# A change to a kernel

A Trainium2 kernel in raw Bass. Each change is traced through the code before it is run; then its result is given, and at the end why.

## The inputs

From the reference program:

~~~python
D_MODEL = 2048
BATCH = 1
SEQ = 256
DEPTH = 1
N_HEADS = 16
Q_LORA_RANK = 512
KV_LORA_RANK = 512
QK_NOPE_DIM = 128
QK_ROPE_DIM = 64
V_HEAD_DIM = 128
ROPE_THETA = 10000.0
ATTN_WIDTH = N_HEADS * V_HEAD_DIM
Q_BLOCK = 128
POOL_WIDTH = D_MODEL // 2
POOL_WINDOWS = (2, 4, 8, 16)
POOL_GROUPS = len(POOL_WINDOWS)
POOL_GROUP_DIM = POOL_WIDTH // POOL_GROUPS
N_MEM = 256
MEM_HEADS = 4
MEM_HEAD_DIM = D_MODEL // MEM_HEADS
D_FF = 5632
CONV_WIDTH = 3
EPS = 1e-6
IN_SIZES = (Q_LORA_RANK, KV_LORA_RANK, QK_ROPE_DIM, POOL_WIDTH, D_MODEL, D_MODEL)
D_IN = Q_LORA_RANK + KV_LORA_RANK + QK_ROPE_DIM + POOL_WIDTH + 2 * D_MODEL
kernel_name = "hybrid_mla_pool_memxattn_convffn"
_drawn_inputs = setup_inputs
def setup_inputs(seed: int = 0) -> dict:
    key = jax.random.key(seed)
    ks = iter(jax.random.split(key, 40))
    L = DEPTH
    def w(shape, fan_in):
        return jax.random.normal(next(ks), shape, jnp.float32) * fan_in ** -0.5
    def gain(shape):
        return 1.0 + 0.05 * jax.random.normal(next(ks), shape, jnp.float32)
    x = jax.random.normal(next(ks), (BATCH, SEQ, D_MODEL), jnp.float32)
    mem = jax.random.normal(next(ks), (BATCH, N_MEM, D_MODEL), jnp.float32)
    offset = jax.random.randint(next(ks), (BATCH, 1), 0, 4096, jnp.int32)
    positions = (offset + jnp.arange(SEQ, dtype=jnp.int32)[None, :]).astype(jnp.int32)
    return {
        "x": x,
        "mem": mem,
        "positions": positions,
        "g_mix_pre": gain((L, D_MODEL)),
        "w_in": w((L, D_MODEL, D_IN), D_MODEL),
        "g_q_a": gain((L, Q_LORA_RANK)),
        "w_q_b": w((L, Q_LORA_RANK, N_HEADS * (QK_NOPE_DIM + QK_ROPE_DIM)), Q_LORA_RANK),
        "g_kv_a": gain((L, KV_LORA_RANK)),
        "w_kv_b": w((L, KV_LORA_RANK, N_HEADS * (QK_NOPE_DIM + V_HEAD_DIM)), KV_LORA_RANK),
        "w_attn_br": w((L, ATTN_WIDTH, D_MODEL), ATTN_WIDTH),
        "w_pool_grp": w((L, POOL_GROUPS, POOL_GROUP_DIM, POOL_GROUP_DIM), POOL_GROUP_DIM),
        "pool_scale": gain((L, POOL_WIDTH)),
        "w_pool_br": w((L, POOL_WIDTH, D_MODEL), POOL_WIDTH),
        "w_mix_out": w((L, D_MODEL, D_MODEL), D_MODEL),
        "g_mix_post": gain((L, D_MODEL)),
        "g_mem_pre": gain((L, D_MODEL)),
        "g_mem_kv": gain((L, D_MODEL)),
        "w_mem_q": w((L, D_MODEL, D_MODEL), D_MODEL),
        "w_mem_kv": w((L, D_MODEL, 2 * D_MODEL), D_MODEL),
        "w_mem_o": w((L, D_MODEL, D_MODEL), D_MODEL),
        "g_mem_post": gain((L, D_MODEL)),
        "g_ffn_pre": gain((L, D_MODEL)),
        "w_ffn_in": w((L, D_MODEL, 2 * D_FF), D_MODEL),
        "conv_w": w((L, CONV_WIDTH, 2 * D_FF), CONV_WIDTH),
        "conv_b": 0.01 * jax.random.normal(next(ks), (L, 2 * D_FF), jnp.float32),
        "w_ffn_out": w((L, D_FF, D_MODEL), D_FF),
        "g_ffn_post": gain((L, D_MODEL)),
    }
def setup_inputs(seed=0):
    import zlib
    import numpy as np
    out = dict(_drawn_inputs(seed))
    spreads = {}
    factors = {'g_q_a': 7.245, 'g_kv_a': 4.976, 'conv_b': 7.934, 'pool_scale': 7.794}
    for name, (base, spread) in spreads.items():
        noise = np.random.default_rng([zlib.crc32(name.encode()), seed]).standard_normal(out[name].shape)
        drawn = base * np.exp(spread * noise) if base else spread * noise
        out[name] = __import__('jax').numpy.asarray(drawn.astype(out[name].dtype))
    for name, factor in factors.items():
        out[name] = (out[name] * factor).astype(out[name].dtype)
    return out
~~~

## The kernel

This version passes the check below. Parts that the changes do not touch are left out, as marked.

~~~python
from contextlib import ExitStack
import numpy as np
import concourse.bass as bass
from concourse import mybir
ALU = mybir.AluOpType
ACT = mybir.ActivationFunctionType
AX = mybir.AxisListType
F32 = mybir.dt.float32
F32R = mybir.dt.float32r
I32 = mybir.dt.int32
P = 128
NEG = -1.0e30
# ... lines 13 to 15 left out
RAW_SLOTS = 4
AHEAD = 4
CHUNK_IN = 64
WARM_UP = 12
# ... lines 20 to 23 left out
def hybrid_layer(nc, a, out, x3_spill):
    S, D = a["x"].shape[1:]
    TT = S // P
    KD = D // P
# ... lines 28 to 36 left out
    NC = 512
# ... lines 38 to 44 left out
    MSCALE = float(MHD ** -0.5)
    V_LAT = 0
# ... lines 47 to 56 left out
    V_FIN = V_MO + ND * 8
# ... lines 58 to 84 left out
    T_X, T_Q, T_C, T_D, T_Y, T_O = 0, 8, 10, 12, 16, 20
# ... lines 86 to 111 left out
    def sb_two(scope, name, shape):
        with nc.sbuf_tensor(name + "_words", shape, F32R) as words:
            pass
        return sb(scope, name, shape), words
    def sem(name):
        return ctx.enter_context(nc.semaphore(name))
    raw = sb(ctx, "raw", [P, RAW_SLOTS, 2, 2 * NC])
    whi = sb(ctx, "whi", [P, AHEAD, 2 * NC], F32R)
    wlo = sb(ctx, "wlo", [P, AHEAD, 2 * NC], F32R)
    ident = sb(ctx, "ident", [P, P])
    gmix = sb(ctx, "gmix", [P, KD])
# ... lines 123 to 131 left out
    actA = sb(life_a, "actA", [P, 2, KD, S], F32R)
    mixmem = ExitStack()
    actB = sb(mixmem, "actB", [P, 2, KD, S], F32R)
    bufX, bufX_words = sb_two(mixmem, "bufX", [P, TT, D])
# ... lines 136 to 225 left out
                     for t in (asum, asum_words))
    ones = cu[:, 0, 0:P]
    rdiag = cu[:, 1, :].rearrange("p (t s) -> p t s", t=TT)
    k_half = [gp_sb[:, b, :].rearrange("p (h s) -> p h s", h=2) for b in range(TT)]
    mq_sb = kch[:, :, :]
    mk_hi, mk_lo = (t[:, :].rearrange("p (d s) -> p d s", s=S) for t in (kvh, kvl))
    mv_hi, mv_lo = (t[:, :].rearrange("p (b n) -> p b n", n=NC) for t in (kvh, kvl))
    psum = ctx.enter_context(nc.psum_tensor("bank", [P, 8, 512], F32))
    bank = [psum[:, i, :] for i in range(8)]
    acc = bank[0:2]
    tr = bank[2:4]
    sc = bank[4:6]
    at = bank[6:8]
    four = bank[2:4] + bank[6:8]
# ... lines 240 to 246 stand in the diff
    t_filled, t_hi, t_out = sem("t_filled"), sem("t_hi"), sem("t_out")
    at_filled, at_out = sem("at_filled"), sem("at_out")
    x_in = [sem(f"x_in{q}") for q in range(ND)]
    gm_in, g_in, c_in, pos_in = sem("gm_in"), sem("g_in"), sem("c_in"), sem("pos_in")
    ident_ok, consts_ok, pm_ok, pm_step = sem("ident_ok"), sem("consts_ok"), sem("pm_ok"), sem("pm_step")
    part_zero = sem("part_zero")
    sq_done, sum_done, var_done, std_done, rstd_done = (sem(n) for n in (
        "sq_done", "sum_done", "var_done", "std_done", "rstd_done"))
    rope_step, trig_ok, abs_ok, rope_ok, ang_ok = (sem(n) for n in (
        "rope_step", "trig_ok", "abs_ok", "rope_ok", "ang_ok"))
    z_ok, q_filled, q_copied_out, q_sum, k_filled, k_copied_out, k_sum = (sem(n) for n in (
        "z_ok", "q_filled", "q_copied_out", "q_sum", "k_filled", "k_copied_out", "k_sum"))
    s_filled, s_max, s_nmax, s_exp, s_rsum, s_norm = (sem(n) for n in (
        "s_filled", "s_max", "s_nmax", "s_exp", "s_rsum", "s_norm"))
    mp_ok, kpe_zero, kpe_copied = sem("mp_ok"), sem("kpe_zero"), sem("kpe_copied")
    mrg_mul, mrg_ok = sem("mrg_mul"), sem("mrg_ok")
    mem_ok, keys_filled, keys_copied, keys_sum = (sem(n) for n in (
        "mem_ok", "keys_filled", "keys_copied", "keys_sum"))
    mem_in, x_again, gpost_in = sem("mem_in"), sem("x_again"), sem("gpost_in")
    y_gained, res_done = sem("y_gained"), sem("res_done")
    m_filled, m_max, m_nmax, m_exp, m_rsum, m_norm = (sem(n) for n in (
        "m_filled", "m_max", "m_nmax", "m_exp", "m_rsum", "m_norm"))
    mpT_filled, mpT_hi, mpT_out = sem("mpT_filled"), sem("mpT_hi"), sem("mpT_out")
    mq_hi, kv_hi, kv_lo = sem("mq_hi"), sem("kv_hi"), sem("kv_lo")
    spill, x3_in, stored = sem("spill"), sem("x3_in"), sem("stored")
    ga_filled, conv_step, gconv, uconv, gelu_ok, f_mul, f_hi, f_lo = (sem(n) for n in (
        "ga_filled", "conv_step", "gconv", "uconv", "gelu_ok", "f_mul", "f_hi", "f_lo"))
    half_out, sum_step, rdiag_ok, r_filled, r_out = (sem(n) for n in (
        "half_out", "sum_step", "rdiag_ok", "r_filled", "r_out"))
    b_loaded = [sem(f"b_loaded{h}") for h in range(2 * RAW_SLOTS)]
    f_added, xs_step, xs_full, xs_hi, xs_lo, q_copied, y_step = (sem(n) for n in (
# ... lines 278 to 284 left out
    def filled(f):
        return f + 1 if isinstance(f, int) and f < T_Y else f + 1 - 4
# ... lines 287 to 292 left out
    def f32(ap):
        return ap.bitcast(F32)
    def kpe_halves(v):
        both = whi[:, v % AHEAD, 0:8 * ROPE].rearrange("p (k n) -> p k n", n=2 * ROPE)
        src = raw[:, (v // 2) % RAW_SLOTS, v % 2, 0:4 * ROPE].rearrange("p (k n) -> p k n", n=ROPE)
# ... lines 298 to 322 left out
        elif u[2] in BRINGS:
# ... lines 324 to 344 left out
        def load(c, cs, src, n, kts=4):
# ... lines 346 to 445 left out
    def _(pool):
# ... lines 447 to 463 left out
        for g, w in enumerate(WINDOWS):
            for pm, queries in ((pm0, S), (pm1, P)):
# ... lines 466 to 473 left out
                pool.tensor_tensor(pm[:, g, 0:P], pm[:, g, 0:P], ident[:, :], ALU.subtract).then_inc(pm_ok, 1)
# ... lines 475 to 481 left out
        with pool.Fori(0, ND) as i:
            for t in range(TT):
                pool.wait_ge(acc_out[t], U_ATT + 4 * i + 3)
                ya = bufY[:, t, bass.ds(i * NC, NC)]
                pool.tensor_tensor(ya, ya, gp_sb[:, t, :], ALU.mult).then_inc(mp_ok, 1)
        def post(n, y, gain, k, cols=ND):
            pool.wait_ge(gpost_in, 16 * (k + 1))
            for j in range(cols):
                for t in range(TT):
                    pool.wait_ge(sq_done, SQ[n] + 2 * j + t + 1)
                    ya = y[:, t, j * NC:(j + 1) * NC]
                    pool.tensor_tensor(ya, ya, gain[:, j * NC:(j + 1) * NC], ALU.mult).then_inc(y_gained, 1)
# ... lines 494 to 497 left out
    def _(pe):
        def half(t, vs, lhs, kts, n, u, first, last, to=acc):
            s = vs % AHEAD
            if first and to[t] is acc[t] and not (isinstance(u, int) and u == 0):
                pe.wait_ge(acc_out[t], u)
            for kk, k in enumerate(kts):
                hi, lo = lhs(0, k)[:, t * P:(t + 1) * P], lhs(1, k)[:, t * P:(t + 1) * P]
                wh, wl = whi[:, s, kk * n:(kk + 1) * n], wlo[:, s, kk * n:(kk + 1) * n]
                f, l = first and kk == 0, last and kk == len(kts) - 1
                pe.matmul(to[t][:, 0:n], hi, wh, start=f, stop=False)
                pe.matmul(to[t][:, 0:n], hi, wl, start=False, stop=False)
                mm = pe.matmul(to[t][:, 0:n], lo, wh, start=False, stop=l)
            return mm
        def unit(v, vs, lhs, kts, n, u, first, last, to=acc):
            pe.wait_ge(lo_done, v + 1)
            mm = half(0, vs, lhs, kts, n, u, first, last, to)
            if last:
                mm.then_inc(acc0_ready, 1)
            half(1, vs, lhs, kts, n, u, first, last, to).then_inc(w_used, 1)
        def lhsA(part_, k):
            return actA[:, part_, k, :]
        def lhsB(part_, k):
            return actB[:, part_, k, :]
        def t_wait(f):
            if not (isinstance(f, int) and f < 2):
                pe.wait_ge(t_out, f - 1)
        def turn(dst, words):
            return pe.transpose(dst.bitcast(F32R), words, ident_r[:, :])
        def t_fill(f, fs, src, k, banks=tr):
            if banks is tr:
                t_wait(f)
            elif fs >= 4:
                pe.wait_ge(t_out, f - 3)
            for j in range(2):
                for t in range(TT):
                    o = j * S + t * P
                    mm = turn(banks[fs % len(banks)][:, o:o + P], src[:, t, (k + j) * P:(k + j + 1) * P])
            mm.then_inc(t_filled, 1)
        def at_wait(f):
            if not (isinstance(f, int) and f < 2):
                pe.wait_ge(at_out, f - 1)
        pe.wait_ge(ident_ok, 1)
        def keep_warm(times):
            for _ in range(times):
                pe.transpose(sc[0][:, 0:P], ident[:, :], ident[:, :])
        keep_warm(WARM_UP)
        pe.wait_ge(gm_in, 16)
# ... lines 545 to 571 stand in the diff
        mm.then_inc(w_used, 1)
        x_fill(2)
        x_fill(3)
        pe.wait_ge(hi_done, V_LAT + 2)
        pe.wait_ge(t_out, T_X + 2)
        for part_ in range(2):
            for t in range(TT):
                products(acc[t], t, V_LAT + 1, lhsA, (2, 3), part_, whi)
        pe.wait_ge(lo_done, V_LAT + 2)
        for t in range(TT):
            mm = products(acc[t], t, V_LAT + 1, lhsA, (2, 3), 0, wlo)
        mm.then_inc(w_used, 1)
        for v in range(16):
            if 1 < v < 8:
                pe.wait_ge(t_out, T_X + v + 1)
            if v > 1:
                unit(V_LAT + v, v, lhsA, (2 * (v % 8), 2 * (v % 8) + 1), NC, U_LAT + v // 8, v % 8 == 0, v % 8 == 7)
            if 0 < v < 5:
                x_fill(v + 3)
# ... lines 591 to 599 left out
        for v in range(16):
            unit(V_POOLIN + v, v, lhsA, (2 * (v % 8), 2 * (v % 8) + 1), NC, U_POOLIN + v // 8, v % 8 == 0, v % 8 == 7)
# ... lines 602 to 604 left out
        def pooled(f):
# ... lines 606 to 612 left out
            mm.then_inc(t_filled, 1)
        pe.wait_ge(pm_ok, 8)
        def kpe_unit(v):
# ... lines 616 to 619 left out
            for kk in range(4):
                both = whi[:, s, kk * 2 * ROPE:(kk + 1) * 2 * ROPE]
                for h in range(2):
                    mm = pe.matmul(acc[0][:, 0:S], both, actA[:, h, 4 * v + kk, :],
                                   start=(v == 0 and kk == 0 and h == 0), stop=(v == 3 and kk == 3 and h == 1))
# ... lines 625 to 641 left out
        for g in range(4):
            pe.wait_ge(lo_done, V_GRP + g + 1)
            pe.wait_ge(t_out, T_D + g + 1)
# ... lines 645 to 659 left out
        with pe.Fori(0, ND // 2) as i:
            for m in range(2):
                for k in range(4):
                    if m == 0:
                        pe.wait_ge(t_out, T_Y + k + 1)
# ... lines 665 to 687 left out
        def pair_job(i, m, k):
# ... lines 689 to 713 left out
            if k == 4:
# ... lines 715 to 723 left out
                mm.then_inc(t_filled, 1)
        with pe.Fori(0, NQ) as i:
            v, u = V_ATT + 24 * i, U_ATT + 4 * i
            for k in range(24):
                if k < 2:
                    if k == 0:
                        pe.wait_ge(t_out, T_O + 2 * i)
# ... lines 731 to 759 left out
        def ya_column(n, job):
            for k in range(8):
                if isinstance(n, int) and n == 0 and k == 6:
                    pe.wait_ge(t_out, T_O + 8)
                unit(V_YA + 8 * n + k, k, lhs_o, (2 * k, 2 * k + 1), NC, U_YA + n, k == 0, k == 7)
                job(k)
        pe.wait_ge(t_out, T_O + 7)
# ... lines 767 to 769 left out
        for k in range(8):
            if k < 6 and k % 2 == 0:
                pe.wait_ge(t_out, T_MRG + k + 2)
            if k == 6:
                pe.wait_ge(t_out, T_MRG + 8)
# ... lines 775 to 807 left out
        pe.wait_ge(t_out, T_MEM + 8)
# ... lines 809 to 817 left out
        def mem_head(n):
            def job(k):
# ... lines 820 to 846 left out
                if k in (5, 6):
# ... lines 848 to 858 left out
                    mm.then_inc(t_filled, 1)
            return job
        pe.wait_ge(t_out, T_X2 + 8)
# ... lines 862 to 864 left out
        pe.wait_ge(t_out, T_MOUT + 6)
        for k in range(8):
            if k == 6:
                mem_head(ND - 1)(6)
            if k >= 6:
                pe.wait_ge(t_out, T_MOUT + k + 1)
# ... lines 871 to 875 left out
        def x3_fill(f):
            j, t = X3_ORDER[f]
            pe.wait_ge(res_done, x3_at(j, t))
            if f >= 4:
                pe.wait_ge(t_out, T_X3 + f - 3)
            for i in range(4):
                mm = turn(four[f % 4][:, i * P:(i + 1) * P], bufX_words[:, t, (4 * j + i) * P:(4 * j + i + 1) * P])
            mm.then_inc(t_filled, 1)
# ... lines 884 to 921 left out
        def ffn_turn(i, first):
            for k in range(4 if first else 0, 16):
                v, kts = V_FIN + k, (2 * k, 2 * k + 1)
                if first and k == 4:
                    pe.wait_ge(t_out, T_X3 + 6)
                    pe.wait_ge(hi_done, v + 1)
# ... lines 928 to 934 left out
                elif first and k == 6:
                    pe.wait_ge(t_hi, 2 * (T_X3 + 7) + 2)
# ... lines 937 to 940 left out
                    pe.wait_ge(t_out, T_X3 + 8)
# ... lines 942 to 958 left out
        for t in range(TT):
            for k in range(4):
                f, v, kts = T_X3 + 2 * t + k // 2, V_FIN + k, (2 * k, 2 * k + 1)
                if (t, k) == (1, 0):
                    pe.wait_ge(t_hi, 2 * f + 2)
                    products(gate[1], 1, v, lhsA, kts, 0, whi, True)
                    products(gate[1], 1, v, lhsA, kts, 0, wlo)
                    pe.wait_ge(t_out, f + 1)
                    mm = products(gate[1], 1, v, lhsA, kts, 1, whi)
                elif (t, k) == (0, 3):
                    pe.wait_ge(hi_done, v + 1)
# ... lines 970 to 973 left out
                else:
                    if k % 2 == 0:
                        pe.wait_ge(t_out, f + 1)
# ... lines 977 to 995 left out
        def plain(n, t, opens, closes):
            p, kp, c = FOUT[n]
            dst = bank[((B11, B12), (B21, B22))[t][c]]
            for kk in range(2):
                hi, lo = (gT[:, h, 2 * kp + kk, t * P:(t + 1) * P] for h in range(2))
                mm = split3(dst, hi, lo, V_FOUT + n, kk, opens and kk == 0, closes and kk == 1)
            return mm
        def formed(n, opens, closes):
            p, g, f = FOUT[n]
            dst = bank[{"w11": Q1, "w21": B11, "w22": B12, "f7": B21, "f4": Q5, "f6": Q6, "f5": Q7}[f]]
            for kk in range(2):
                if f == "w11":
                    hi, lo = (gT[:, h, 4 * g + kk, 0:P] for h in range(2))
                elif f == "w21":
                    hi, lo = (gT[:, h, 4 * g + 2 + kk, 0:P] for h in range(2))
                elif f == "f7":
                    hi, lo = (gT[:, h, 4 * g + 2 + kk, P:S] for h in range(2))
                else:
                    x = XS[{"f4": 0, "f6": 1, "f5": 2, "w22": 3}[f]]
                    hi, lo = (x[:, h, 2 * g + kk, :] for h in range(2))
                mm = split3(dst, hi, lo, V_FOUT + n, kk, opens and kk == 0, closes and kk == 1)
# ... lines 1017 to 1023 left out
        def fout(p, to):
# ... lines 1025 to 1027 left out
            for n in range(START[p], to):
# ... lines 1029 to 1046 left out
                else:
                    for t, b in enumerate(banks_of(n)):
# ... lines 1049 to 1051 left out
        pe.wait_ge(gconv, 2 * NF)
        fout(0, START[1])
        fout(1, NU - 4)
        for n in range(NU - 4, NU):
            pe.wait_ge(lo_done, V_FOUT + n + 1)
            mm = plain(n, 0, False, n == NU - 1)
        mm.then_inc(acc0_ready, 1)
        for n in range(NU - 4, NU):
            mm = plain(n, 1, False, n == NU - 1)
        mm.then_inc(w_used, 4)
    @block.scalar
    def _(act):
        def hi(v, vs):
            if isinstance(v, int) and v >= N_UNITS:
# ... lines 1066 to 1073 stand in the diff
                act.wait_ge(w_used, v - AHEAD + 1)
            if isinstance(v, int) and V_KPE <= v < V_GRP:
                his, _, src = kpe_halves(v)
                act.activation(his, src, ACT.Copy).then_inc(hi_done, 1)
                return
            w = width(v)
            act.activation(whi[:, vs % AHEAD, 0:w], raw[:, c, vs % 2, 0:w], ACT.Copy).then_inc(hi_done, 1)
        def hi_at(base, i, per, k):
            ks = base + k + AHEAD
            c = (ks // 2) % RAW_SLOTS
            if isinstance(i, int):
                v = ks + per * i
                if v < N_UNITS:
                    hi(v, v)
# ... lines 1088 to 1091 left out
            act.activation(whi[:, ks % AHEAD, 0:w], raw[:, c, ks % 2, 0:w], ACT.Copy).then_inc(hi_done, 1)
        def evac(u, v, dst, n=None, width=NC, func=ACT.Copy, src=acc):
            if n is not None:
                act.wait_ge(rstd_done, normed(n))
            for t in range(TT):
# ... lines 1097 to 1100 left out
                scale = 1.0 if n is None else rstd[:, n, t:t + 1]
                act.activation(dst[t], src[t][:, 0:width], func, scale=scale).then_inc(acc_out[t], 1)
        def square(n, k, src, dst=None, squares=sc[0][:, :]):
# ... lines 1104 to 1111 left out
        def square_of(n, t):
            act.wait_ge(sq_done, SQ[n] + 6 + t)
            act.activation(sc[0][:, :], acc[t][:, :], ACT.Square,
# ... lines 1115 to 1118 left out
        def t_split(f, fs, dst, scale=None, ready=None, banks=tr, gains=gcol):
            if ready is None:
                act.wait_ge(t_filled, filled(f))
            else:
                act.wait_ge(w_used, ready)
            for j in range(2):
                act.activation(dst[j], banks[fs % len(banks)][:, j * S:(j + 1) * S], ACT.Copy,
                               scale=1.0 if scale is None else gains[:, scale + j:scale + j + 1]).then_inc(t_hi, 1)
        def at_copy(f, fs, dst, width=512, parts=P):
            act.wait_ge(at_filled, f + 1)
            act.activation(dst, at[fs % 2][0:parts, 0:width], ACT.Copy).then_inc(at_out, 1)
        act.dma_start(gmrow[:, :], a["g_mix_pre"][0].rearrange("(k p) -> k p", p=P)).then_inc(gm_in, 16)
        act.wait_ge(ident_ok, 1)
        act.activation(ident_r[:, :], ident[:, :], ACT.Copy).then_inc(ident_ok, 1)
        act.wait_ge(at_filled, 1)
        act.activation(gmix[:, :], sc[1][:, 0:KD], ACT.Copy).then_inc(at_out, 1)
# ... lines 1135 to 1142 stand in the diff
        act.wait_ge(part_zero, 1)
        for k in range(16):
            if k < 4:
                x_split(k + 4)
            if k in (6, 15):
                evac(U_LAT + k // 8, V_LAT + 8 * (k // 8) + 7, [zlat[:, k // 8, t, :] for t in range(TT)], N_X)
            if k == 5:
                root(N_X)
            hi_at(V_LAT, 0, 16, k)
            if k == 0:
                act.wait_ge(x_first, 16)
            if k < 4:
                act.wait_ge(x_in[k], 16)
                for t in range(TT):
# ... lines 1157 to 1182 left out
        for k in range(8):
            if k == 3:
                act.wait_ge(w_used, V_KPE + 4)
                act.activation(kpe_raw[:, :], acc[0][:, 0:S], ACT.Copy).then_inc(kpe_copied, 1)
            if k >= 4:
                g = k - 4
                t_split(T_Y + g, g, [actB[:, 0, KP + 2 * g + j, :] for j in range(2)], G_POOL + 2 * g,
                        V_GRP + g + 1, banks=four)
            if k == 4:
                act.wait_ge(acc0_ready, U_KPE + 1)
                for t in range(TT):
                    act.activation(kpe_two[:, t, :], acc[1][:, t * P:(t + 1) * P], ACT.Copy,
                                   scale=rstd[:, N_X, t:t + 1]).then_inc(acc_out[t], 1)
# ... lines 1196 to 1207 left out
        def heads_out(first_filled, nth, v, dst, copied):
            for b in range(2):
# ... lines 1210 to 1213 left out
                act.activation(dst[b], psum[:, 2 + 2 * b:4 + 2 * b, 0:S], ACT.Copy).then_inc(copied, 1)
# ... lines 1215 to 1263 left out
        def branch_out(u, n, v, dst, y):
            for t in range(TT):
# ... lines 1266 to 1269 left out
                act.activation(dst[t], acc[t][:, :], ACT.Copy).then_inc(acc_out[t], 1)
# ... lines 1271 to 1276 left out
        def column(base, u, n, dst, norm, job, y=None, ahead=()):
# ... lines 1278 to 1292 left out
        act.wait_ge(t_out, T_O + 8)
# ... lines 1294 to 1322 left out
        def keys_column(n, job):
            first = FIRST[1 - n % 2]
            for k in range(8):
                if k == 7:
                    for b in range(2):
# ... lines 1328 to 1331 left out
                        act.activation(memk[:, 4 * n + 2 * b:4 * n + 2 * b + 2, :],
                                       psum[:, first[b]:first[b] + 2, 0:S], ACT.Copy).then_inc(keys_copied, 1)
# ... lines 1334 to 1345 left out
        def mem_head(n):
            def job(k):
                if k == 0:
                    for b in range(2):
                        act.wait_ge(at_filled, A_MQ + 2 * n + b + 1)
                        act.activation(mqr[:, 0, 2 * b:2 * b + 2, :].rearrange("p k s -> p (k s)"),
                                       at[(A_MQ + b) % 2][:, :], ACT.Copy).then_inc(mq_hi, 1)
                if k == 2:
                    act.wait_ge(m_nmax, n + 1)
                    for t in range(TT):
                        act.activation(mp_sb[:, t, :], sc[0][:, t * S:(t + 1) * S], ACT.Exp, bias=mnmax[:, t:t + 1],
                                       scale=MSCALE, accum_out=msum[:, t:t + 1]).then_inc(m_exp, 1)
                if k == 4:
                    act.wait_ge(mpT_filled, n + 1)
                    act.activation(mpr[:, 0, :, :], sc[1][:, :].rearrange("p (b s) -> p b s", b=2),
                                   ACT.Copy).then_inc(mpT_hi, 1)
                if k == 3:
                    act.activation(mv_hi, memv[:, :, bass.ds(n * NC, NC)], ACT.Copy).then_inc(kv_hi, 1)
# ... lines 1364 to 1366 left out
                if k == 7 and not (isinstance(n, int) and n == ND - 1):
                    act.activation(mk_hi, memk[:, bass.ds(4 * n + 4, 4), :], ACT.Copy).then_inc(kv_hi, 1)
            return job
        def first_keys(k):
            if k == 7:
                act.wait_ge(keys_sum, 2 * ND)
                act.activation(mk_hi, memk[:, 0:4, :], ACT.Copy).then_inc(kv_hi, 1)
# ... lines 1374 to 1388 left out
        def x3_split(f):
            j, t = X3_ORDER[f]
            act.wait_ge(t_filled, filled(T_X3 + f))
            for i in range(4):
                op = act.activation(actA[:, 0, 4 * j + i, t * P:(t + 1) * P], four[f % 4][:, i * P:(i + 1) * P],
                                    ACT.Copy, scale=gcol[:, G_FFN + 4 * j + i:G_FFN + 4 * j + i + 1])
                if i % 2 == 1:
                    op.then_inc(t_hi, 1)
# ... lines 1397 to 1425 left out
        def up_hi(i, b):
            act.wait_ge(f_mul, 2 * i + b + 1)
            act.activation(gT[:, 0, bass.ds(4 * i + 2 * b, 2), :], cu[:, 2 * b:2 * b + 2, :],
                           ACT.Copy).then_inc(f_hi, 1)
        def ffn_turn(i, first):
            for k in range(16):
# ... lines 1432 to 1436 left out
                elif k % 8 == 7:
# ... lines 1438 to 1441 left out
                    for b in range(2):
                        act.activation(asum[:, m, 2 * b:2 * b + 2, :],
                                       psum[:, FIRST[m][b]:FIRST[m][b] + 2, 0:S], ACT.Copy).then_inc(half_out, 1)
# ... lines 1445 to 1447 left out
                if first and k == 9:
                    act.wait_ge(r_filled, 1)
                    act.activation(rtok[:, :], acc[0][:, 0:S], ACT.Copy).then_inc(r_out, 1)
# ... lines 1451 to 1468 left out
        def f_hi_of(n):
# ... lines 1470 to 1475 left out
            act.activation(whi[:, n % AHEAD, :], form_at(u), ACT.Copy).then_inc(hi_done, 1)
        def xs_split(f, j0, j1, nth):
            act.wait_ge(xs_full, nth)
            act.activation(XS[f][:, 0, j0:j1, :], XF[f][:, 1, j0:j1, :], ACT.Copy).then_inc(xs_hi, 1)
# ... lines 1480 to 1484 left out
        def q_copy(p):
            act.wait_ge(w_used, V_FOUT + FORM_END[p] + 1)
            act.activation(y3[:, 0, 2 * p * NC:(2 * p + 1) * NC], bank[Q1], ACT.Copy).then_inc(q_copied, 1)
# ... lines 1488 to 1519 left out
    def _(dve):
        def lo(v, vs):
            c, w = (vs // 2) % RAW_SLOTS, width(vs)
            dve.wait_ge(hi_done, v + 1)
            if isinstance(v, int) and V_KPE <= v < V_GRP:
                his, los, src = kpe_halves(v)
                dve.tensor_tensor(los, src, f32(his), ALU.subtract).then_inc(lo_done, 1)
                return
            dve.tensor_tensor(wlo[:, vs % AHEAD, 0:w], raw[:, c, vs % 2, 0:w], f32(whi[:, vs % AHEAD, 0:w]),
                              ALU.subtract).then_inc(lo_done, 1)
# ... lines 1530 to 1534 left out
        def t_split(f, fs, hi_, lo_, scale=None, banks=tr, gains=gcol):
            dve.wait_ge(t_hi, 2 * f + 2)
# ... lines 1537 to 1543 left out
            op.then_inc(t_out, 1)
        def tiles(buf, k):
            return [[buf[:, h, k + j, :] for j in range(2)] for h in range(2)]
        def norm(n, parts, width=D):
# ... lines 1548 to 1550 left out
            dve.tensor_scalar(var[:, n, :], ssq[:, n, :], 1.0 / width, EPS, ALU.mult, ALU.add).then_inc(var_done, 1)
            dve.wait_ge(std_done, normed(n))
            dve.reciprocal(rstd[:, n, :], std[:, n, :]).then_inc(rstd_done, 1)
        def latent_norm(n, j):
            dve.wait_ge(rstd_done, normed(n))
            for t in range(TT):
                dve.tensor_scalar(zlat[:, j, t, :], zlat[:, j, t, :], rstd[:, n, t:t + 1], None,
                                  ALU.mult).then_inc(z_ok, 1)
        def variance_of(n, t):
            o = slice(t, t + 1)
# ... lines 1561 to 1563 left out
            dve.tensor_scalar(var[:, n, o], ssq[:, n, o], 1.0 / D, EPS, ALU.mult, ALU.add).then_inc(var_done, 1)
        def rstd_of(n, t):
            o = slice(t, t + 1)
# ... lines 1567 to 1569 left out
        def last_gain(t, y, gain):
            o = slice((ND - 1) * NC, ND * NC)
            dve.tensor_tensor(y[:, t, o], acc[t][:, :], gain[:, o], ALU.mult).then_inc(acc_out[t], 1)
# ... lines 1573 to 1577 left out
        def rotate(xs, ys, first_step, rotations):
            if not isinstance(rotations, int):
                dve.wait_ge(rope_ok, rotations)
            for h, x in enumerate(xs):
                x1, x2 = x[:, :, 0:HALF], x[:, :, HALF:ROPE]
                y1, y2 = ys[h][:, :, 0:HALF], ys[h][:, :, HALF:ROPE]
                dve.tensor_tensor(y1, x1, cosT[:, :, :], ALU.mult)
                dve.tensor_tensor(rope_part(h, 0), x2, sinT[:, :, :], ALU.mult)
                dve.tensor_tensor(y2, x2, cosT[:, :, :], ALU.mult)
                last = dve.tensor_tensor(rope_part(h, 1), x1, sinT[:, :, :], ALU.mult)
            last.then_inc(rope_step, 1)
            dve.wait_ge(rope_step, first_step + 1)
            for h, y in enumerate(ys):
                y1, y2 = y[:, :, 0:HALF], y[:, :, HALF:ROPE]
                dve.tensor_tensor(y1, y1, rope_part(h, 0), ALU.subtract)
                last = dve.tensor_tensor(y2, y2, rope_part(h, 1), ALU.add)
            last.then_inc(rope_ok, 1)
        def rope_part(h, j):
            return ropet[:, j, h * TT * HALF:(h + 1) * TT * HALF].rearrange("p (t c) -> p t c", t=TT)
        dve.memset(part[:, :, :, :], 0.0).then_inc(part_zero, 1)
# ... lines 1598 to 1604 stand in the diff
            lo(k, k)
        for k in range(16):
            if k < 4:
                x_split(k + 4)
            if k == 5:
                norm(N_X, 8)
            lo_at(V_LAT, 0, 16, k)
            if k == 14:
                dve.wait_ge(pos_in, 16)
                dve.wait_ge(consts_ok, 1)
                step(dve.tensor_copy(posf[:, :], pos_i[:, :]))
                for t in range(TT):
                    step(dve.tensor_scalar(ang[:, t, :], invf[:, :], posf[:, t:t + 1], None, ALU.mult))
                step(dve.tensor_scalar(turns[:, :, :], ang[:, :, :], float(1 / (2 * np.pi)), ROUND, ALU.mult, ALU.add))
                step(dve.tensor_scalar(turns[:, :, :], turns[:, :, :], ROUND, None, ALU.subtract))
                for c in (TWO_PI_A, TWO_PI_B, TWO_PI_C):
                    step(dve.scalar_tensor_tensor(out=ang[:, :, :], in0=turns[:, :, :], scalar=-c,
                                                  in1=ang[:, :, :], op0=ALU.mult, op1=ALU.add))
                step(dve.tensor_scalar(ang[:, :, :], ang[:, :, :], 3.1415925, -3.1415925, ALU.min, ALU.max))
                step(dve.scalar_tensor_tensor(out=turns[:, :, :], in0=ang[:, :, :], scalar=-1.0, in1=ang[:, :, :],
                                              op0=ALU.mult, op1=ALU.min))
# ... lines 1626 to 1640 left out
        for k in range(8):
            if k >= 4:
                t_split(T_Y + k - 4, k - 4, *tiles(actB, KP + 2 * (k - 4)), G_POOL + 2 * (k - 4), four)
# ... lines 1644 to 1658 left out
        def row_max(n, h):
# ... lines 1660 to 1666 left out
            dve.tensor_scalar(nmax[:, h, :], smax[:, h, :], -SCALE, None, ALU.mult).then_inc(s_nmax, 1)
        def normalise(n, h):
# ... lines 1669 to 1671 left out
            for t in range(TT):
                o = slice(t * P, (2 * t + 1) * P)
                dve.tensor_scalar(prob[:, h, o], prob[:, h, o], rsum[:, h, t:t + 1], None,
                                  ALU.mult).then_inc(s_norm, 1)
# ... lines 1676 to 1718 left out
        def merge(n):
            def job(k):
                if k == 0:
                    for t in range(TT):
# ... lines 1723 to 1725 left out
                        dve.tensor_tensor(y, y, g, ALU.mult).then_inc(mrg_mul, 1)
# ... lines 1727 to 1735 left out
        def mem_split(k):
# ... lines 1737 to 1740 left out
            if k < 4:
                for t in range(TT):
                    o = memv[:, t, k * NC:(k + 1) * NC]
                    dve.tensor_scalar(o, o, rstd[:, N_MEM, t:t + 1], None, ALU.mult).then_inc(mem_ok, 1)
# ... lines 1745 to 1749 left out
        def residual(n, q, y, x, dst, gained):
            t, o = q % 2, slice(q // 2 * NC, (q // 2 + 1) * NC)
            dve.wait_ge(y_gained, gained + q + 1)
            dve.scalar_tensor_tensor(out=dst[:, t, o], in0=y[:, t, o], scalar=rstd[:, n, t:t + 1], in1=x[:, t, o],
                                     op0=ALU.mult, op1=ALU.add).then_inc(res_done, 1)
# ... lines 1755 to 1783 left out
        def mem_head(n):
            def job(k):
                if k == 0:
                    for b in range(2):
                        dve.wait_ge(mq_hi, 2 * n + b + 1)
                        hi_, lo_ = (mqr[:, h, 2 * b:2 * b + 2, :].rearrange("p k s -> p (k s)") for h in range(2))
                        dve.tensor_tensor(lo_, at[(A_MQ + b) % 2][:, :], f32(hi_), ALU.subtract).then_inc(at_out, 1)
                if k == 1:
# ... lines 1792 to 1795 left out
                    dve.tensor_scalar(mnmax[:, :], mmax[:, :], -MSCALE, None, ALU.mult).then_inc(m_nmax, 1)
                if k == 3:
# ... lines 1798 to 1800 left out
                    for t in range(TT):
                        dve.tensor_scalar(mp_sb[:, t, :], mp_sb[:, t, :], mrsum[:, t:t + 1], None,
                                          ALU.mult).then_inc(m_norm, 1)
                if k == 4:
                    dve.wait_ge(kv_hi, 2 * n + 2)
                    dve.tensor_tensor(mv_lo, memv[:, :, bass.ds(n * NC, NC)], f32(mv_hi),
                                      ALU.subtract).then_inc(kv_lo, 1)
                    dve.wait_ge(mpT_hi, n + 1)
                    dve.tensor_tensor(mpr[:, 1, :, :], sc[1][:, :].rearrange("p (b s) -> p b s", b=2),
                                      f32(mpr[:, 0, :, :]), ALU.subtract).then_inc(mpT_out, 1)
                if k in (5, 6):
                    t_split(T_MOUT + 2 * n + k - 5, k - 5, *tiles(actB, 4 * n + 2 * (k - 5)))
                if k == 7 and not (isinstance(n, int) and n == ND - 1):
                    dve.wait_ge(kv_hi, 2 * n + 3)
                    dve.tensor_tensor(mk_lo, memk[:, bass.ds(4 * n + 4, 4), :], f32(mk_hi),
                                      ALU.subtract).then_inc(kv_lo, 1)
            return job
        def first_keys(k):
            if k == 7:
                dve.wait_ge(kv_hi, 1)
                dve.tensor_tensor(mk_lo, memk[:, 0:4, :], f32(mk_hi), ALU.subtract).then_inc(kv_lo, 1)
# ... lines 1822 to 1833 left out
        def x3_residual(j, t):
# ... lines 1835 to 1839 left out
            dve.scalar_tensor_tensor(out=bufX[:, t, o], in0=bufY[:, t, o], scalar=rstd[:, N_Y2, t:t + 1],
                                     in1=bufX[:, t, o], op0=ALU.mult, op1=ALU.add).then_inc(res_done, 1)
        def x3_split(f):
            j, t = X3_ORDER[f]
            dve.wait_ge(t_hi, 2 * (T_X3 + f) + 2)
# ... lines 1845 to 1849 left out
            op.then_inc(t_out, 1)
# ... lines 1851 to 1875 left out
        def conv(src, dst, col, first_step, done):
            tile = [(src[j], dst[:, j, :],
                     [ccol[:, c, bass.ds(col + j, 1)] for c in range(4)]) for j in range(2)]
            for x, y, w in tile:
                dve.tensor_scalar(y, x, w[2], w[3], ALU.mult, ALU.add).then_inc(conv_step, 1)
            for j, (x, y, w) in enumerate(tile):
                dve.wait_ge(conv_step, first_step + j + 1)
                dve.scalar_tensor_tensor(out=y[:, 1:S], in0=x[:, 0:S - 1], scalar=w[1], in1=y[:, 1:S],
                                         op0=ALU.mult, op1=ALU.add).then_inc(conv_step, 1)
# ... lines 1885 to 1889 left out
        def halves(i, m, b):
# ... lines 1891 to 1895 left out
            dve.tensor_tensor(a, a, rtok[:, :].unsqueeze(1).broadcast_to([P, 2, S]), ALU.mult).then_inc(sum_step, 1)
# ... lines 1897 to 1899 left out
        def up_conv(i, b):
# ... lines 1901 to 1904 left out
            dve.tensor_tensor(u, u, cg[:, 2 * b:2 * b + 2, :], ALU.mult).then_inc(f_mul, 1)
        def up_lo(i, b):
            dve.wait_ge(f_hi, 2 * i + b + 1)
            g = [gT[:, h, bass.ds(4 * i + 2 * b, 2), :] for h in range(2)]
            dve.tensor_tensor(g[1], cu[:, 2 * b:2 * b + 2, :], f32(g[0]), ALU.subtract).then_inc(f_lo, 1)
# ... lines 1910 to 1953 left out
        def f_lo_of(n):
            dve.wait_ge(hi_done, V_FOUT + n + 1)
            dve.tensor_tensor(wlo[:, n % AHEAD, :], form_at(FOUT[n]), f32(whi[:, n % AHEAD, :]),
                              ALU.subtract).then_inc(lo_done, 1)
# ... lines 1958 to 1971 left out
        def xs_make(i0, i1, n, batch):
# ... lines 1973 to 1978 left out
            if n == 0:
                dve.wait_ge(w_used, V_FOUT)
                dve.tensor_tensor(s_(0, 1), x(0, 0, 1), x(0, 1, 1), ALU.subtract)
                dve.tensor_tensor(s_(0, 0), x(1, 0, 1), x(1, 1, 1), ALU.subtract).then_inc(xs_step, 1)
            elif n == 1:
                dve.tensor_tensor(s_(2, 1), x(0, 0, 0), x(0, 0, 1), ALU.subtract)
                dve.tensor_tensor(s_(2, 0), x(1, 0, 0), x(1, 0, 1), ALU.subtract).then_inc(xs_step, 1)
# ... lines 1986 to 1990 left out
            elif n == 3:
                dve.wait_ge(xs_full, 4 * batch + 1)
                dve.tensor_tensor(s_(1, 1), s_(0, 1), x(0, 0, 0), ALU.subtract).then_inc(xs_step, 1)
            elif n == 4:
                dve.wait_ge(xs_step, done + 3)
                dve.tensor_tensor(s_(1, 1), s_(1, 1), x(1, 0, 0), ALU.subtract).then_inc(xs_full, 1)
# ... lines 1997 to 2002 left out
            else:
# ... lines 2004 to 2006 left out
                dve.tensor_tensor(xs[:, 1], XF[f][:, 1, 2 * i0:2 * i1, :], f32(xs[:, 0]), ALU.subtract).then_inc(xs_lo, 1)
# ... lines 2008 to 2068 left out
        def out_gain(t):
            o = slice((ND - 1) * NC, ND * NC)
            dve.wait_ge(y_step, 8 + 7 + t)
            dve.tensor_tensor(bank[(B12, B22)[t]], y3[:, t, o], gpost3[:, o], ALU.mult).then_inc(acc_out[t], 1)
        def out_residual(j, t):
# ... lines 2074 to 2078 left out
            dve.scalar_tensor_tensor(out=y3[:, t, o], in0=bank[(B12, B22)[t]], scalar=rstd[:, N_Y3, t:t + 1],
                                     in1=x3[:, t, o], op0=ALU.mult, op1=ALU.add).then_inc(res_done, 1)
# ... lines 2081 to 2106 left out
~~~

## The check

Each version is built for the chip and then run in the instruction-level simulator with its race detector on. The run must end, and the outputs must be finite and agree with the reference within bounds. A version can fail by a data race, a semaphore race, a deadlock, NaN or inf, wrong values, a read of memory that it has not written, or a refusal by the build. The simulator fills memory that was never written with NaN and refuses most reads of bytes that still belong to an earlier tile. The race detector takes semaphore waits and drains, with what follows from them, as order. Queue order serves between TensorE's matmuls and transposes, except in the row-tile case below; on another engine it does not order a compute instruction's write after an earlier compute instruction's read, whatever the distance. It also counts as data races, when nothing orders them, two engines on one PSUM bank and 32-partition quadrant, reads included; two matmuls from different row tiles of one tiling mode into one bank and quadrant; and two Pool instructions in which different Q7 cores both read or both write the same 16 partitions, the cores being counted from each operand's start partition. A wait on an engine's compute instruction covers its earlier compute instructions. Most reads of SBUF or PSUM bytes last written under another tensor's name are refused, padding included.

## Change 1, to the kernel above

~~~diff
--- before.py
+++ after.py
@@ -240,7 +240,8 @@
     gate = (acc[0], sc[1])
     FIRST = ((0, 4), (2, 6))
     w_loaded = [sem(f"w_loaded{s}") for s in range(RAW_SLOTS)]
-    w_first, w_third, x_first = sem("w_first"), sem("w_third"), sem("x_first")
+    w_first, w_third, x_first, hi_half, x_lo0 = (sem(n) for n in (
+        "w_first", "w_third", "x_first", "hi_half", "x_lo0"))
     hi_done, lo_done, w_used = sem("hi_done"), sem("lo_done"), sem("w_used")
     acc0_ready = sem("acc0_ready")
     acc_out = [sem("acc0_out"), sem("acc1_out")]
@@ -545,27 +546,35 @@
         pe.transpose(sc[1][:, 0:KD], gmrow[:, :], ident[0:KD, 0:KD]).then_inc(at_filled, 1)
         pe.wait_ge(ident_ok, 2)
         def x_fill(k):
-            if k == 0:
-                pe.wait_ge(x_first, 16)
-            elif k == 1 or k % 2 == 0:
+            if k == 1 or k % 2 == 0:
                 pe.wait_ge(x_in[k // 2], 16)
             t_fill(T_X + k, k, bufX_words, 2 * k, four)
-        x_fill(0)
-        keep_warm(WARM_UP)
-        def products(dst, t, v, lhs, kts, part_, weights, first=False):
+        pe.wait_ge(x_first, 16)
+        for j in range(2):
+            for t in range(TT):
+                mm = turn(four[3 * j][:, t * P:(t + 1) * P], bufX_words[:, t, j * P:(j + 1) * P])
+        mm.then_inc(t_filled, 1)
+        keep_warm(WARM_UP - 5)
+        def products(dst, t, v, lhs, kts, part_, weights, first=False, half_of=(0, 1)):
             s = v % AHEAD
-            for kk, k in enumerate(kts):
+            for kk in half_of:
+                k = kts[kk]
                 mm = pe.matmul(dst[:, :], lhs(part_, k)[:, t * P:(t + 1) * P],
                                weights[:, s, kk * NC:(kk + 1) * NC], start=first and kk == 0, stop=False)
             return mm
-        pe.wait_ge(hi_done, 1)
-        pe.wait_ge(t_hi, 2)
-        products(acc[0], 0, V_LAT, lhsA, (0, 1), 0, whi, True)
-        x_fill(1)
-        products(acc[1], 1, V_LAT, lhsA, (0, 1), 0, whi, True)
-        pe.wait_ge(t_out, T_X + 1)
-        for t in range(TT):
-            products(acc[t], t, V_LAT, lhsA, (0, 1), 1, whi)
+        for kk in range(2):
+            if kk == 0:
+                pe.wait_ge(hi_half, 1)
+                pe.wait_ge(t_hi, 1)
+            else:
+                x_fill(1)
+                pe.wait_ge(hi_done, 1)
+                pe.wait_ge(t_hi, 2)
+            for t in range(TT):
+                products(acc[t], t, V_LAT, lhsA, (0, 1), 0, whi, True, (kk,))
+            pe.wait_ge((x_lo0, t_out)[kk], 1)
+            for t in range(TT):
+                products(acc[t], t, V_LAT, lhsA, (0, 1), 1, whi, False, (kk,))
         pe.wait_ge(lo_done, 1)
         for t in range(TT):
             mm = products(acc[t], t, V_LAT, lhsA, (0, 1), 0, wlo)
@@ -1066,8 +1075,8 @@
                 return
             c = (vs // 2) % RAW_SLOTS
             turn = v // 8 if isinstance(v, int) else None
-            if turn == 0 and v in (0, 2):
-                act.wait_ge(w_first if v == 0 else w_third, 16)
+            if turn == 0 and v == 2:
+                act.wait_ge(w_third, 16)
             else:
                 act.wait_ge(w_loaded[c], CHUNK_IN * (turn + 1))
             if v >= AHEAD:
@@ -1135,8 +1144,14 @@
         act.wait_ge(at_out, 1)
         def x_split(k):
             t_split(T_X + k, k, [actA[:, 0, 2 * k + j, :] for j in range(2)], 2 * k, banks=four, gains=gmix)
-        x_split(0)
-        hi(0, 0)
+        act.wait_ge(t_filled, filled(T_X))
+        for j in range(2):
+            act.activation(actA[:, 0, j, :], four[3 * j][:, 0:S], ACT.Copy,
+                           scale=gmix[:, j:j + 1]).then_inc(t_hi, 1)
+            if j == 0:
+                act.wait_ge(w_first, 16)
+            o = slice(j * NC, (j + 1) * NC)
+            act.activation(whi[:, 0, o], raw[:, 0, 0, o], ACT.Copy).then_inc((hi_half, hi_done)[j], 1)
         for k in range(1, 4):
             x_split(k)
             hi(k, k)
@@ -1598,7 +1613,12 @@
         dve.wait_ge(at_out, 1)
         def x_split(k):
             t_split(T_X + k, k, *tiles(actA, 2 * k), 2 * k, four, gmix)
-        x_split(0)
+        for j in range(2):
+            dve.wait_ge(t_hi, j + 1)
+            op = dve.scalar_tensor_tensor(out=actA[:, 1, j, :], in0=four[3 * j][:, 0:S],
+                                          scalar=gmix[:, j:j + 1], in1=f32(actA[:, 0, j, :]),
+                                          op0=ALU.mult, op1=ALU.subtract)
+            op.then_inc((x_lo0, t_out)[j], 1)
         lo(0, 0)
         for k in range(1, 4):
             x_split(k)
~~~

### Trace

1. The hunks in order.
- Hunk 1: two new semaphores, `hi_half` and `x_lo0`.
- Hunk 2 (PE): fill 0 is written out by hand, with chunk j going to `four[3 * j]`. `keep_warm` drops to 7 trips. `products` gains `half_of`. Unit 0 is reordered by `kk` with waits on `hi_half`, `t_hi`, `hi_done`, `x_lo0`, `t_out`, and `x_fill(1)` moves into `kk == 1`.
- Hunk 3 (ACT `hi`): the `v == 0` case and its `w_first` wait leave the function.
- Hunk 4 (ACT): `x_split(0)` and `hi(0, 0)` become a loop over j that reads `four[3 * j]`, writes `actA[:, 0, j, :]` and `whi[:, 0, o]`, and increments `t_hi`, `hi_half`, `hi_done`.
- Hunk 5 (DVE): `x_split(0)` becomes two ops that read `four[3 * j]`, write `actA[:, 1, j, :]`, and increment `x_lo0`, then `t_out`.

2. Banks. `four = bank[2:4] + bank[6:8]`, so `four[0]` is bank 2, `four[1]` bank 3, `four[2]` bank 6, `four[3]` bank 7. With S = 256 and TT = 2, new fill 0 writes bank 2 columns 0:256 (chunk 0) and bank 7 columns 0:256 (chunk 1). `acc` is banks 0 and 1, `keep_warm` writes bank 4, the `gmrow` transpose bank 5. `x_fill(k)` calls `t_fill(T_X + k, k, ..., four)` and writes `banks[fs % 4]`: fill 1 bank 3, fill 2 bank 6, fill 3 bank 7, fill 4 bank 2. Bank 7 therefore now has two users among fills 0 to 3.

3. Does the PE refill bank 7 before its readers finish? `t_fill` with `banks=four` waits only under `elif fs >= 4`, so `x_fill(3)` has no wait of its own. The readers of chunk 1 are ACT j = 1 (raises `t_hi` to 2) and DVE j = 1 (raises `t_out` to 1). In the PE stream `kk == 1` holds `pe.wait_ge(t_hi, 2)` and `pe.wait_ge((x_lo0, t_out)[kk], 1)`, the latter being `t_out >= 1`. Both stand before `x_fill(2)` and `x_fill(3)`, which follow `mm.then_inc(w_used, 1)`. Those two waits close the refill of bank 7.

4. Bank 2 refill. `x_fill(4)` runs at v = 1 with `pe.wait_ge(t_out, f - 3)`, that is `t_out >= 1`. That increment sits on DVE j = 1 and covers DVE j = 0; ACT j = 0 is covered by `t_hi >= 1`, already waited. Fill 5 waits `t_out >= 2` for bank 3, fill 7 waits `t_out >= 4` for bank 7's fill 3 contents. These counts are unchanged.

5. ACT and DVE on one bank. The Trainium skill, page "PSUM — Partial Sum Buffer", states that two engines on one bank and quadrant collide even when both only read. DVE j = 0 reads bank 2 after `t_hi >= 1`, so after ACT's only read of bank 2; ACT j = 1 is then on bank 7. DVE j = 1 reads bank 7 after `t_hi >= 2`. ACT's next read of bank 7 is `x_split(3)`, behind `t_filled >= filled(3) = 4`, which the PE raises only after the `t_out >= 1` wait of step 3. ACT's next read of bank 2 needs `t_filled >= 5`, likewise behind that wait. No overlap is left.

6. PE writes against first reads. `t_filled` is attached to the last of four `turn` calls; ACT waits `filled(T_X) = 1` before both reads. The wait on that instruction covers the earlier transposes. DVE inherits the order through `t_hi`. While those reads run, the PE touches banks 4, 0, 1 and 3 only. ACT reads bank 3 after `t_filled >= 2`.

7. Semaphore counts. Fill 0 gives `t_filled` +1, `t_hi` +2, `t_out` +1, `hi_done` +1, as before, so DVE's `2 * f + 2` and `lo`'s `v + 1` keep their meaning. `hi_half` and `x_lo0` each get one increment and one wait. `t_hi` comes from ACT alone, so value 1 means j = 0. Each new ACT and DVE instruction carries one `then_inc`.

8. Deadlock? ACT j = 0 needs `t_filled >= 1` and `w_first`; ACT j = 1 needs nothing further. PE `kk == 0` needs `hi_half`, `t_hi >= 1`, then `x_lo0`, which DVE gives after `at_out >= 1` and `t_hi >= 1`. PE `kk == 1` needs `x_in[0]`, `hi_done >= 1`, `t_hi >= 2`, `t_out >= 1`. None of these producers waits on a PE event later than fill 0. The chain advances.

9. Operands of the products. `kk == 0` reads `actA[:, 0, 0]` (`t_hi >= 1`), `whi[:, 0, 0:512]` (`hi_half`), then `actA[:, 1, 0]` (`x_lo0`). `kk == 1` reads `actA[:, 0, 1]` (`t_hi >= 2`), `whi[:, 0, 512:1024]` (`hi_done >= 1`), `actA[:, 1, 1]` (`t_out >= 1`). `lo(0, 0)` reads all of `whi` slot 0 after `hi_done >= 1`, which sits on the second copy and covers the first.

10. Accumulation flags. `start=first and kk == 0` is true once for bank 0 and once for bank 1, each the first matmul there. For `kk == 1`, `first` is True but `kk == 0` is false, so nothing is cleared. Transposes into bank 3 touch another bank. Each bank receives hi·whi and lo·whi for k = 0, 1 and then hi·wlo for both: the same six products in another order, a rounding-level difference.

11. Removed waits. `x_first` is restated before fill 0. With k = 0 never passed, `x_fill` waits as before for k = 1, 2, 4, 6. `w_first` is restated before the first `whi` copy and holds for the second. `hi(0, 0)` had no `w_used` wait since 0 < AHEAD. The two copies span 0:1024 of `raw[:, 0, 0]`; unit 0 uses `2 * NC` columns of `whi`, which agrees. The body of `width` and the `w_first` load are left out. The `t_wait` guard concerns `tr` only.

12. Legality and values. The DVE op has one PSUM tensor input, an SBUF second input and SBUF pointer scalar, both from partition 0, and computes x·gain − hi. The body of DVE's `t_split` is left out, so the form cannot be compared line by line; the indices `gmix[:, j:j + 1]` match `gains[:, scale + j]` with scale 0. `gmix` is ordered by `at_out >= 1` on both engines. Columns 0:256 of both banks are written through `psum` before being read. Any DMA-queue waits on these counters are in left-out lines, and the counts they would use are unchanged.

13. Weighing. No printed line shows a fault. The riskiest new access is the use of bank 7 for chunk 1 of fill 0, refilled by `x_fill(3)` without its own wait; `pe.wait_ge((x_lo0, t_out)[kk], 1)` at `kk == 1`, with `pe.wait_ge(t_hi, 2)`, closes it. The version should pass.

Verdict before the run: it passes the check (chance of passing: 88 in 100).

### Result

The version passed the check. It also gave the right result on a Trainium2 chip.

## Why change 1 passed

A near version failed with a data race:

~~~text
PsumBankConflict: PSUM bank conflict (core 0): DVE READ(bank) and the earlier Activation READ(bank) both use PSUM bank 2, partitions 0-31, and nothing orders them: the earlier instruction is Activation instruction #6 and engine DVE is only synchronized with Activation instructions through #4.
Prior Instruction I-6521 : ACT Activation out=[dt.float32r@actA_set+256:[[8192, 128], [1, 256]]] in=[dt.float32@bank_set+1280:[[4096, 128], [1, 256]], 0, dt.float32@gmix_set+1:[[16, 128], [1, 1]], 0] func=ActivationFunctionType.Copy  update:S[t_hi]++1
[cut]
~~~

From that version to this one:

~~~diff
--- before.py
+++ after.py
@@ -547,10 +547,12 @@
         pe.wait_ge(ident_ok, 2)
         def x_fill(k):
-            if k == 0:
-                pe.wait_ge(x_first, 16)
-            elif k == 1 or k % 2 == 0:
+            if k == 1 or k % 2 == 0:
                 pe.wait_ge(x_in[k // 2], 16)
             t_fill(T_X + k, k, bufX_words, 2 * k, four)
-        x_fill(0)
+        pe.wait_ge(x_first, 16)
+        for j in range(2):
+            for t in range(TT):
+                mm = turn(four[3 * j][:, t * P:(t + 1) * P], bufX_words[:, t, j * P:(j + 1) * P])
+        mm.then_inc(t_filled, 1)
         keep_warm(WARM_UP - 5)
         def products(dst, t, v, lhs, kts, part_, weights, first=False, half_of=(0, 1)):
@@ -1145,5 +1147,5 @@
         act.wait_ge(t_filled, filled(T_X))
         for j in range(2):
-            act.activation(actA[:, 0, j, :], four[0][:, j * S:(j + 1) * S], ACT.Copy,
+            act.activation(actA[:, 0, j, :], four[3 * j][:, 0:S], ACT.Copy,
                            scale=gmix[:, j:j + 1]).then_inc(t_hi, 1)
             if j == 0:
@@ -1614,5 +1616,5 @@
         for j in range(2):
             dve.wait_ge(t_hi, j + 1)
-            op = dve.scalar_tensor_tensor(out=actA[:, 1, j, :], in0=four[0][:, j * S:(j + 1) * S],
+            op = dve.scalar_tensor_tensor(out=actA[:, 1, j, :], in0=four[3 * j][:, 0:S],
                                           scalar=gmix[:, j:j + 1], in1=f32(actA[:, 0, j, :]),
                                           op0=ALU.mult, op1=ALU.subtract)
~~~

The change lets DVE start on chunk 0 after `dve.wait_ge(t_hi, j + 1)` at j = 0, while ScalarE has yet to read chunk 1. The original kept both chunks in one bank, protected by `dve.wait_ge(t_hi, 2 * f + 2)`, which covers both ScalarE reads. With that wait loosened, `four[3 * j]` keeps the version right: chunk 0 sits in bank 2, chunk 1 in bank 7.

The deciding rule is in the Trainium skill, "PSUM — Partial Sum Buffer": two engines on one bank and quadrant collide, even two readers at disjoint columns. The message agrees.

The near version read `four[0][:, j * S:(j + 1) * S]` on both engines. I-6521 reads `bank_set+1280`, which is 2 × 512 + 256: bank 2, column 256, with `gmix_set+1`, so ScalarE's j = 1. The DVE instruction is cut from the message; it is likely j = 0, whose `t_hi >= 1` reaches #4 and not #6. The near version on a chip: not run.

Borrowing bank 7 opens a second risk, since `x_fill(3)` rewrites it with no wait of its own. `pe.wait_ge(t_hi, 2)` and `pe.wait_ge((x_lo0, t_out)[kk], 1)` at `kk == 1` precede it and cover both readers.

The trace in hindsight. Step 5 decided it: DVE reads bank 2 while ScalarE is on bank 7, the pair that the near version broke. Step 13 ranked the bank 7 refill as riskiest; step 3 closes it correctly, but the only failure shown is step 5's pair. Step 11 rested on the left-out `width` and `w_first` load, step 12 on the left-out body of DVE's `t_split` and the DMA-queue waits, and step 8 on the left-out producer of `x_in[0]`. The pass and the right result on the chip settle those doubts for these inputs.

To carry over. When a change loosens a wait so that VectorE starts on part of a PSUM fill while ScalarE still reads the rest, check that the parts lie in different banks or quadrants, since disjoint columns are not enough. Then check which wait orders the next TensorE write into the borrowed bank after both readers.
